# A change to a kernel

A Trainium2 kernel in raw Bass. Each change is traced through the code before it is run; then its result is given, and at the end why.

## The inputs

From the reference program:

~~~python
D_MODEL = 1024
BATCH = 1
SEQ = 256
DEPTH = 2
GRID_W = 64
CTX_LEN = 256
MIX_WIDTH = D_MODEL
A_WIDTH = MIX_WIDTH // 2
B_WIDTH = MIX_WIDTH - A_WIDTH
SHORT_CONV_W = 3
CONFORMER_CONV_W = 31
AB_IN = 3 * A_WIDTH + 2 * B_WIDTH
C_HEAD_DIM = 64
C_V_DIM = 2 * C_HEAD_DIM
C_HEADS = (MIX_WIDTH // 2) // C_V_DIM
C_QK = C_HEADS * 2 * C_HEAD_DIM
C_V = C_HEADS * C_V_DIM
HY_WIDTH = MIX_WIDTH - C_V
CD_IN = 2 * C_QK + C_V + 3 * HY_WIDTH
Q_BLOCK = 128
ROPE_THETA = 10000.0
HY_BANDS = 16
HY_EMB = 2 * HY_BANDS + 1
HY_ORDER = 64
HY_MIN_DECAY = math.log(1e-2) / 1.5
HY_MAX_DECAY = math.log(1e-2) / 0.3
N_EXPERTS = 16
EXPERT_FF = 1024
EC_CAPACITY = 2
NORM_EPS = 1e-6
SUBLN_EPS = 1e-5
NA_HEADS = 8
NA_HEAD_DIM = 64
NA_WIN_ROWS = 8
NA_WIN_COLS = 16
NA_QCOL_BLOCK = NA_WIN_COLS
NA_KCOL_BLOCK = 2 * NA_WIN_COLS
SW_HEADS = 8
SW_KV_HEADS = 2
SW_HEAD_DIM = 64
SW_WINDOW = 128
SW_BLOCK = 128
REL_BUCKETS = 32
REL_MAX_DIST = 128
D_FF = 2816
N_BRANCHES = 2
EPS = 1e-6
NEG = -1e30
def setup_inputs(seed=0):
    out = dict(first_inputs(seed))
    for name, value in second_inputs(seed + 1).items():
        if name != "x":
            out[name + "_2"] = value
    return out
def setup_inputs(seed=0):
    import zlib
    import numpy as np
    out = dict(_drawn_inputs(seed))
    spreads = {}
    factors = {'conv_b_bias': 7.278,
     'ln_b_g': 2.731,
     'ln_b_b': 8.0,
     'g_q': 4.969,
     'g_k': 5.701,
     'lam_q2': 8.0,
     'lam_k2': 6.277,
     'g_subln': 3.351,
     'hf_b1': 3.569,
     'hf_freq': 4.902,
     'hf_b2': 2.731,
     'mix_norm_2': 3.719,
     'b_gate_2': 8.0,
     'na_q_norm_2': 8.0,
     'na_k_norm_2': 8.0,
     'na_rpb_2': 4.141,
     'sw_q_norm_2': 8.0,
     'sw_k_norm_2': 8.0,
     'sw_sink_2': 8.0,
     't5_rel_table_2': 8.0}
    for name, (base, spread) in spreads.items():
        noise = np.random.default_rng([zlib.crc32(name.encode()), seed]).standard_normal(out[name].shape)
        drawn = base * np.exp(spread * noise) if base else spread * noise
        out[name] = jnp.asarray(drawn.astype(out[name].dtype))
    for name, factor in factors.items():
        out[name] = (out[name] * factor).astype(out[name].dtype)
    return out
~~~

## The kernel

This version passes the check below. Parts that the changes do not touch are left out, as marked.

~~~python
import math
import numpy as np
import concourse.bass as bass
from concourse import mybir
F32 = mybir.dt.float32
ACT = mybir.ActivationFunctionType
ALU = mybir.AluOpType
AX = mybir.AxisListType
P = 128
D = 1024
KB = D // P
T = 256
NS = 2
# ... lines 14 to 17 left out
NE, CAP = 16, 32
# ... lines 19 to 22 left out
GRID = 64
# ... lines 24 to 35 left out
    at, out = 0, {}
# ... lines 37 to 47 left out
KEPT, NKEPT = columns(("ident", P), ("ones", P), ("halves", P), ("rope_swap", P), ("slot_no", CAP))
# ... lines 49 to 79 left out
def kept_constants():
    halves = np.kron(np.eye(2), np.ones((DH, DH)))
# ... lines 82 to 85 left out
    return np.concatenate([np.eye(P), np.ones((P, P)), halves, swap, slot_no], axis=1).astype(np.float32)
# ... lines 87 to 98 left out
def middle_constants():
# ... lines 100 to 102 left out
    row, col = (tok // GRID).astype(f32), (tok % GRID).astype(f32)
    f = np.arange(P) % DH
    ang = np.where((f < 32)[:, None], row[None], col[None]).astype(f32) * inv[f % 16][:, None]
# ... lines 106 to 121 left out
class Signal:
    def __init__(self, nc, name, known, unit=1):
        self.name, self.unit, self.n = name, unit, 0
        self.sem = nc.alloc_semaphore(name)
        self.known, self.table = known.get(name), {}
    def up(self, key=None, steps=1):
        self.n += steps * self.unit
        if key is not None:
            assert key not in self.table, key
            self.table[key] = self.n
        return self.sem, steps * self.unit
    def at(self, key):
        return self.sem, 1 if self.known is None else self.known[key]
    def now(self):
        return self.sem, self.n
class Engine:
    def __init__(self, eng):
        self.eng, self.seen = eng, {}
    def wait_ge(self, sem, value):
        if value > self.seen.get(sem.name, 0):
            self.seen[sem.name] = value
            self.eng.wait_ge(sem, value)
class Box:
    pass
def chunk_plan(a):
    plan = []
    def add(name, src):
        plan.append((name, src, src.shape[0] // P))
# ... lines 150 to 158 stand in the diff
                for q in range(KB // 2):
                    rows = w[l, e, :, 2 * P * q:2 * P * (q + 1)] if (e, which) == (NE - 1, 2) else w[l, e, 2 * P * q:2 * P * (q + 1), :]
                    add(("expert", l, e, which, q), rows)
    column = lambda g, j: a["w_in_ab"][0][:, AW * AB_COLUMN[g] + P * j:AW * AB_COLUMN[g] + P * j + P]
    step = lambda kind, j: add(("in_ab", kind, j), np.concatenate([column(g, j) for g in AB_GROUPS[kind]], axis=1))
    for c in range(KB // 2):
        for h in range(2):
            add(("ada_columns", h, c), a["w_ada"][0, :, D * h + 256 * c:D * h + 256 * c + 256])
        if c < FIRST_STEPS:
            step(*AB_STEPS[c])
    for n, (kind, j) in enumerate(AB_STEPS):
        if n >= FIRST_STEPS:
            step(kind, j)
        for l, pair, q in AB_QUARTERS[n] if n >= FIRST_STEPS else []:
            ada_quarter(l, pair, q)
        if n == FIRST_STEPS - 1:
            for l, pair, q in sum(AB_QUARTERS[:FIRST_STEPS], []):
                ada_quarter(l, pair, q)
    for jp in dict.fromkeys(j // 2 for j in AB_OUT_ORDER):
# ... lines 178 to 194 stand in the diff
        for c in range(FB // 2):
            add(("gate", l, n, c), gate[:, 256 * c:256 * c + 256])
            add(("up", l, n, c), up[:, 256 * c:256 * c + 256])
        for c in range(FB // 2):
            add(("down", l, n, c), down[256 * c:256 * c + 256, :])
    for l in range(LAYERS):
        ffn(l, 1)
        for c in (0, 1, 2, 3, 6, 7, 8, 4, 5, *range(9, 17)):
            add(("in_2", l, c), a["w_in_2"][l][:, 256 * c:256 * c + 256])
        for n, w in (("na", a["w_branch_na_2"]), ("sw", a["w_branch_sw_2"])):
            for c in range(2):
                add(("branch", l, n, c), w[l][:, 512 * c:512 * c + 512])
        for c in range(KB // 2):
# ... lines 208 to 213 stand in the diff
_QUARTERS = [(l, pair, q) for l, pair in ((0, 1), (0, 2), (1, 0)) for q in range(KB // 2)]
AB_QUARTERS = [_QUARTERS[n:n + 1] for n in range(4)] + [_QUARTERS[n:n + 2] for n in range(4, 12, 2)]
CONVS = ((0, 0), (0, 1), (1, 0), (1, 1), (0, 2), (1, 2))
def conv_chunk(c, n):
    return 1536 + (512, 1024, 0)[n] + 256 * c
WEIGHT_SUMS = (4, 5)
PRODUCTS = ((0, 1, 2), (3, 4, 5))
FIRST_BANK, TURN_BANK = 6, 7
# ... lines 222 to 245 left out
def pack_stream(plan):
    out = np.empty((len(plan), P * SLOT), np.float32)
    for i, n in transfers(plan):
        to = out[i:i + n].reshape(P, n, SLOT)
        for c, (_, src, k) in enumerate(plan[i:i + n]):
            to[:, c] = src.reshape(k, P, -1).transpose(1, 0, 2).reshape(P, SLOT)
    return out.reshape(-1)
def memory(nc):
    M = Box()
# ... lines 255 to 265 left out
        at = top[0]
# ... lines 267 to 276 left out
    M.ring = [hold(f"ring{s}", 2 * SLOT) for s in range(SLOTS // 2)]
    M.H, M.U = hold("hidden", NS, KB, T), hold("normed", NS, KB, T)
    M.vec, M.kept = hold("vectors", NVEC), hold("kept", NKEPT)
    M.lvec = hold("layer_vectors", LAYERS, NLVEC)
    M.sinks = hold("sinks", LAYERS, SW_H)
    modulation = top[0]
    M.MOD = hold("modulation", 2, 6, KB, NS)
    M.FOLD = hold("folded_gains", 2, 2, KB, NS)
    M.small = hold("small", 256)
    M.cond = M.small.rearrange("p (k m) -> p k m", k=KB)
    M.eps = hold("epsilons", 2)
    arena = top[0]
    assert arena + 4 * ARENA <= nc.sbuf_usable_end
    M.banks = [nc.alloc_psum_tensor(f"bank{b}", [P, 512], F32) for b in range(8)]
    end1 = ARENA - NMIDDLE - 2048 - TT * 2 * T
    far = Carve(end1, ARENA)
    M.dft, M.HF = far("dft", TT, 2 * T), far("filter_freq", 4, AW)
    M.COS, M.SIN = far("cos", T), far("sin", T)
    at = far.at
    M.idft, M.htok = far("idft", 4, T), Carve(at, ARENA)("hf_taps", TT, AW)
    ab = M.ab = Box()
    c = Carve(0, end1)
    M.ada_row, M.ada_turned = c("ada_row", 512), c("ada_turned", 2, 32)
# ... lines 300 to 312 left out
    ab.ones = ab.mean[:, 0:P]
    ab.decay = ab.Y[:, JB:JB + TT, :]
    M.moe = []
    for l in range(2):
        m = Box()
        S = NS - l
        m.streams = tuple(range(S))
        n = 2 * S * KB * NE + 2 * S * NE + 16
        c = Carve(end1 - n, end1)
        m.WR, m.shift, m.groups = c(f"moe{l}_router", S, KB, 2, NE), c(f"moe{l}_shift", S * NE), c(f"moe{l}_groups", S * NE)
        m.root, m.rinv = c(f"moe{l}_root", 8), c(f"moe{l}_rinv", 8)
        m.U2T = (M.U if S == NS else M.U[:, 0:1]).rearrange("p s k t -> p (s k t)").rearrange("p (b d) -> p b d", d=D)
# ... lines 325 to 331 left out
        at = -(-third.at // 8) * 8
# ... lines 333 to 336 left out
        m.YG = (last if l else third)(f"moe{l}_results", S, D)
# ... lines 338 to 340 left out
        if l:
            m.ada_row, m.ada_turned = last("ada_late_row", 2 * P), last("ada_late_turned", 2 * 4 * NS)
        c = Carve(at, at + 2048)
        m.W0, m.W1, m.mask, m.cum, m.ones_row = (c(f"moe{l}_{n}", T) for n in ("top0", "top1", "mask", "cum", "ones"))
# ... lines 345 to 347 left out
    M.more_ring = {0: [[chunk("ring_filter_freq", end1 + TT * 2 * T), chunk("ring_pads", -(-low // 8) * 8)],
                       [chunk("ring_z", -(-low // 8) * 8 + SLOT), chunk("ring_filter", -(-high // 8) * 8)]],
                   1: [[put("ring_low", arena + 4 * n, 2 * SLOT)], [put("ring_high", arena + 4 * (n + 2 * SLOT), 2 * SLOT)],
                       [put("ring_far", arena + 4 * end1, 2 * SLOT)],
                       [M.H[:, 1].rearrange("p k t -> p (k t)"), M.U[:, 1].rearrange("p k t -> p (k t)")]]}
# ... lines 353 to 357 left out
    cd.Q, cd.K, cd.V = c("cd_q", HEADS, T), c("cd_k", HEADS, NS * T), c("cd_v", NS * TT, HEADS * P)
# ... lines 359 to 368 left out
    M.squares = {"moe0": ab.sq, "moe1": m.SG.rearrange("p (n t) -> p n t", n=2), "cd": cd.sq}
    cd.last_sq = [M.moe[0].SG, cd.sq[:, 1], cd.sq[:, 0]]
    M.squares_sum = {"moe0": ab.SG, "moe1": m.HT.rearrange("p a b -> p (a b)")[:, 0:T], "cd": cd.rinv}
# ... lines 372 to 399 left out
    y.sq = spare[:, 0:1024].rearrange("p (n t) -> p n t", n=2)
    y.sq8, y.sq8_heads = M.H[:, 1], heads[:, 0:KB * T].rearrange("p (n t) -> p n t", t=T)
    y.hid = spare[:, 0:512].rearrange("p (t n) -> p t n", t=TT)
    y.SC = [spare[:, 512 * n:512 * n + 512].rearrange("p (t k) -> p t k", t=TT) for n in range(2)]
    y.PT = [spare[:, 1024 + 512 * n:1536 + 512 * n].rearrange("p (k q) -> p k q", k=TT) for n in range(2)]
    y.t1 = [y.KA[:, 2 * n:2 * n + 2, :] for n in range(2)]
    y.g8, y.stats = [M.small[:, 2 * l:2 * l + 2] for l in range(LAYERS)], M.small[:, 16:16 + 16 * 8]
    y.rinv_t = M.small[:, 144:144 + TT]
# ... lines 408 to 420 stand in the diff
SWAP_BANK = {"k": (6, 7, 6, 7), "q": (6, 7, 4, 5)}
def vec_of(M):
    def vec(name, i=0, n=1):
        at = VEC[name][0] + i
        return M.vec[:, at:at + n]
    return vec
def kept_of(M, name):
    at, n = KEPT[name]
# ... lines 429 to 431 left out
        at = LVEC[name][0] + i
# ... lines 433 to 446 left out
    S = Box()
    S.tensor = Signal(nc, "tensor_done", known)
    S.scalar = Signal(nc, "scalar_done", known)
    S.vector = Signal(nc, "vector_done", known)
    S.pool = Signal(nc, "pool_done", known)
    S.chunk = Signal(nc, "chunk_free", known)
    S.landed = [Signal(nc, f"landed{s}", known, 16) for s in range(SLOTS + 12)]
    S.into = {n: Signal(nc, f"in_{n}", known, 16) for n in
              ("vectors", "kept", "x", "ctx", "filter", "decay", "dft", "middle", "idft", "layers", "late", "sw_bias", "na_bias")}
    S.distance = Signal(nc, "out_distance", known, 16)
    S.sent = Signal(nc, "out_sent", known, 16)
    return S
class Ring:
    def __init__(self, plan, M, S):
        self.plan, self.S = plan, S
        self.index = {name: i for i, (name, _, _) in enumerate(plan)}
# ... lines 463 to 466 left out
        at = lambda *name: self.index[name] // 2
        come = self.come = [at("expert", 0, 0, 0, 0), at("expert", 1, 0, 0, 0) + 2]
        go = [at("expert", 0, NE // 2, 0, 0), at("gate", 0, 1, 0)]
        waiting, self.place, self.before = list(range(own)), {}, {}
        last = {}
        for p in range(-(-len(plan) // 2)):
# ... lines 473 to 479 left out
            self.place[p], self.before[p] = x, last.get(x)
# ... lines 481 to 483 left out
        at = i % 2
# ... lines 485 to 488 left out
        before = self.before[i // 2]
# ... lines 490 to 493 left out
    def tile(self, name):
        i = self.index[name]
        return self.slots(i, 1)[0][0].rearrange("p (k n) -> p k n", k=self.plan[i][2])
# ... lines 497 to 545 left out
def tensor_program(nc, M, S, ring):
    pe = Engine(nc.tensor)
    done, V, A, I = S.tensor, S.vector, S.scalar, S.into
    vec, bank = vec_of(M), M.banks
    ident, ones, halves, swap = (kept_of(M, n) for n in ("ident", "ones", "halves", "rope_swap"))
    U = M.U
    def mm(o, lhsT, rhs, start, stop):
        return nc.tensor.matmul(o, lhsT, rhs, start=start, stop=stop, skip_group_check=True)
    def turn(o, x):
        return nc.tensor.transpose(o, x, ident[0:x.shape[0], 0:x.shape[0]])
    def sum_of_squares(name, l, b, squares):
        pe.wait_ge(*V.at((name, l, "squares")))
        mm(bank[b][:, 0:T], ones, squares[:, 0, :], True, True).then_inc(*done.up((name, l, "sum")))
    def ada_columns(c):
        pe.wait_ge(*A.at("cond"))
# ... lines 561 to 565 left out
        for k in range(KB):
            for j in range(4):
                ins = mm(bank[6][32 * j:32 * j + 32, P * c:P * c + P], M.cond[:, k, :], tiles[j // 2][:, k, P * (j % 2):P * (j % 2) + P],
                         k == 0, k == KB - 1)
        ins.then_inc(*(done.up(("ada_column", c)) if c else ring.free(("ada_columns", 1, 0), 2)))
    def ada_columns_turn(c):
# ... lines 572 to 574 left out
        turn(bank[7][:, P * c:P * c + P], M.ada_row[:, P * c:P * c + P]).then_inc(*done.up(("ada_column_turned", c)))
    def ada_part(l, pair, q, used=None):
        if q == 0:
            pe.wait_ge(*A.at(("ada_row",) + ((l, pair - 1) if pair else (l - 1, 2)) if (l, pair) != (0, 1) else ("ada_column", KB // 2 - 1)))
        tiles = [ring.tile(("ada", l, pair, h, q)) for h in range(2)]
        for h in range(2):
            pe.wait_ge(*ring.landed(("ada", l, pair, h, q)))
        for kk in range(2):
            k = 2 * q + kk
            for j in range(4):
                ins = mm(bank[ADA_BANKS[l, pair][0]][32 * j:32 * j + 32, :], M.cond[:, k, :], tiles[j // 2][:, kk, 512 * (j % 2):512 * (j % 2) + 512],
                         k == 0, k == KB - 1)
                if used and (kk, j) == (0, 0):
                    ins.then_inc(*ring.free(*used))
        ins.then_inc(*ring.free(("ada", l, pair, 1, q), 2))
    def ada_turn(l, pair):
        pe.wait_ge(*A.at(("ada_row", l, pair)))
        for c in range(4):
            ins = turn(bank[ADA_BANKS[l, pair][1]][:, P * c:P * c + P], M.ada_row[:, P * c:P * c + P])
# ... lines 594 to 605 stand in the diff
        pe.wait_ge(*A.at(("section_row", sec)))
        for c in range(2):
            ins = turn(bank[b][:, at + P * c:at + P * c + P], row[:, P * c:P * c + P])
        ins.then_inc(*done.up(("section_turn", sec)))
    def filter_step(n):
        ab = M.ab
        if n < 2:
            w, x, rows = ((ab.fw1, ab.z, 33), (ab.fw2, ab.hid, 64))[n]
# ... lines 614 to 636 left out
    def square_sums_of(squares, S_, b, last):
        for t in range(TT):
            for i in range(S_):
                c = t * S_ + i
                ins = mm(bank[b][:, c:c + 1], squares[:, T * i + P * t:T * i + P * t + P], ones[:, 0:1], (c, last) == (0, False), last)
        return ins
    def square_sums(tag, S_, b):
        pe.wait_ge(*S.pool.at((tag, "squares", KB - 2)))
        square_sums_of(M.squares_sum[tag], S_, b, False)
        pe.wait_ge(*A.at((tag, "square", KB - 1)))
        square_sums_of(M.squares[tag][:, (KB - 1) % 2], S_, b, True).then_inc(*done.up((tag, "sum")))
    def route(l, tag, k):
# ... lines 649 to 656 stand in the diff
        if k % together == together - 1:
            for n in range(4):
                kk, i = k - k % together + n // S_, n % S_
                ins = mm(bank[0][32 * n:32 * n + 32, 0:T], m.WR[:, i, kk].rearrange("p w e -> p (w e)"), M.H[:, i, kk, :], kk < together, k == KB - 1)
            ins.then_inc(*done.up((f"moe{l}", "routed", k)))
        if k == KB - 1:
            square_sums(f"moe{l}", NS - l, 2)
            pe.wait_ge(*A.at((f"moe{l}", "logits")))
# ... lines 665 to 669 left out
        elif l == 0:
            pe.wait_ge(*A.at(("ada_turned", 1, 0)))
# ... lines 672 to 675 left out
    def project_back(l, tag, kind, rhs, w, order):
        for c in range(KB // 2):
# ... lines 678 to 680 left out
            for half in range(2):
                n = 2 * c + half
                b = BACK_BANKS[tag][n % 4]
                if n >= 4:
                    pe.wait_ge(*V.at((tag, "back", n - 4)))
                for i, k in enumerate(order):
                    if tag == "ab" and n == 0:
                        pe.wait_ge(*(A.at(("y_b", k - JB)) if k >= JB else V.at(("y_a", k))))
                    if tag == "cd" and n == 0:
                        pe.wait_ge(*V.at(("hyena_gated", k - HEADS) if k >= HEADS else ("attended", k)))
                    ins = mm(bank[b][:, 0:w], tile[:, k, P * half:P * half + P], rhs[:, k, :], i == 0, i == KB - 1)
# ... lines 692 to 697 stand in the diff
        pe.wait_ge(*V.at("pads_zero"))
        for n in range(6):
            ins = mm(bank[4][:, 0:T], ab.PB[:, 0, 0:P], ab.PA[:, 0, 0:T], n == 0, n == 5)
        ins.then_inc(*done.up("zeros"))
        pe.wait_ge(*V.at("ones"))
        for s in range(NS):
            for i in range(JB):
                pe.wait_ge(*(V if s else A).at(("ab", "square", s, i)))
                for half in range(2):
                    ins = mm(bank[5 - s][:, 0:T], ab.ones, ab.first_sq[:, s, i, T * half:T * half + T], (i, half) == (0, 0), (i, half) == (JB - 1, 1))
# ... lines 708 to 745 left out
        for n, (kind, j) in enumerate(AB_STEPS):
# ... lines 747 to 759 left out
            if n >= FIRST_STEPS - 1:
                for i, quarter in enumerate(AB_QUARTERS[n] if n >= FIRST_STEPS else sum(AB_QUARTERS[:FIRST_STEPS], [])):
                    ada_part(*quarter, (("ada_columns", 1, KB // 2 - 1), 4) if (n, i) == (FIRST_STEPS - 1, 0) else None)
        for n, j in enumerate(AB_OUT_ORDER):
# ... lines 764 to 767 left out
            if n == 0:
                ada_turn(*AB_PAIRS[len(AB_STEPS) - 1])
                pe.wait_ge(*S.pool.at(("ln_total", JB - 1)))
                mm(bank[4][:, :], ones, ab.sum, True, True).then_inc(*done.up("ln_mean"))
            if n == 1:
                pe.wait_ge(*V.at(("filter_taps", TT - 1)))
                pe.wait_ge(*S.pool.at(("ln_squares", JB - 1)))
                mm(bank[5][:, :], ones, ab.sum, True, True).then_inc(*done.up("ln_sum"))
        pe.wait_ge(*A.at("ln_root"))
        pe.wait_ge(*V.at(("centred", 0)))
        project_back(0, "ab", "out_ab", ab.Y, 512, (*range(JB, KB), *range(JB)))
    def moe(l):
        m, S_ = M.moe[l], NS - l
# ... lines 781 to 805 stand in the diff
            pe.wait_ge(*V.at((tag, "hot_w", g)))
            for i in range(S_):
                for t in range(TT):
                    ins = turn(bank[GATHER[0]][:, (2 * i + t) * P:(2 * i + t + 1) * P], m.OH[:, 2 * i + t, :])
            ins.then_inc(*done.up((tag, "scatter", g)))
        XE = m.XE
        GATE, UP, TURN, DOWN, OUT = 0, 1, 3, 4, 5
        GATHER = (2, 5, 6, 7)
        def gather(g, q):
# ... lines 815 to 827 left out
        def into(g, e, which, q):
# ... lines 829 to 833 left out
            for kk in range(2):
                k = 2 * q + kk
                pe.wait_ge(*(V if q % 2 else A).at((tag, "gathered", g, k)))
                for half in range(2):
                    ins = mm(bank[(GATE, UP)[which]][64 * half:64 * half + 64, :], XE[:, k, e, :], w[:, kk, 512 * half:512 * half + 512],
                             k == 0, k == KB - 1)
            ins.then_inc(*ring.free(name))
        def down(g, e, q):
# ... lines 842 to 844 left out
            for kk in range(2):
                k = 2 * q + kk
                half, c = divmod(k, 4)
                for oh in range(2):
                    ins = mm(bank[DOWN][64 * oh:64 * oh + 64, :], m.HT[:, c, 64 * half:64 * half + 64],
                             w[:, kk, 512 * oh:512 * oh + 512], k == 0, k == KB - 1)
# ... lines 851 to 871 left out
        for g in range(NE // EG):
            for e in range(EG):
# ... lines 874 to 892 left out
                if (l, g, e) == (0, 0, 0):
                    pe.wait_ge(*A.at(("ada_turned", 1, 1)))
# ... lines 895 to 920 left out
    def mixer_cd():
        cd = M.cd
        section_part(4, 0)
        pe.wait_ge(*S.pool.at(("cd", "squares", CD_FIRST - 1)))
        square_sums_of(M.squares_sum["cd"], NS, 0, False)
        section_part(4, 1)
        pe.wait_ge(*V.at(("cd", "squares")))
        square_sums_of(cd.last_sq[2], NS, 0, True).then_inc(*done.up(("cd", "sum")))
        section_part(4, 2)
        section_part(4, 3)
        pe.wait_ge(*V.at(("cd", "diagonal")))
        mm(bank[5][:, :], ones, flat(cd.diag), True, True).then_inc(*done.up(("cd", "rinv")))
# ... lines 933 to 955 left out
        for h in range(HEADS):
# ... lines 957 to 959 left out
            if h == 0:
                section_turn(4)
                pe.wait_ge(*V.at("lambda_products"))
                mm(bank[7][:, 0:2], ones, cd.lam[:, 0:2], True, True).then_inc(*done.up("lambda_sums"))
# ... lines 964 to 1022 left out
        def sub_sum(h):
            pe.wait_ge(*A.at(("sub_square", h)))
            mm(bank[5][:, T:2 * T], ones, cd.Y[:, h, :], True, True).then_inc(*done.up(("sub_sum", h)))
# ... lines 1026 to 1091 left out
    def layer(l, rest):
# ... lines 1093 to 1109 left out
        def ffn(n, squares, between=None):
# ... lines 1111 to 1158 left out
            def first_group(gate, up, first, x, z, w, s, t):
# ... lines 1160 to 1189 left out
                for tt in range(TT):
                    ins = mm(bank[TURN_BANK][:, tt:tt + 1], squares[:, 0, P * tt:P * tt + P], ones[:, 0:1], True, True)
# ... lines 1192 to 1223 left out
            for c in range(last):
# ... lines 1225 to 1228 left out
                for what, b in DOWN.items():
                    if c == 0:
                        key = {0: ("x", groups - 1), 1: ("z", groups - 1), 2: ("w", groups - 1)}.get(b, ("w", groups - 2))
# ... lines 1232 to 1262 left out
        before = None
# ... lines 1264 to 1402 left out
def scalar_program(nc, a, M, S, ring):
    act = Engine(nc.scalar)
    done, V, TE, I = S.scalar, S.vector, S.tensor, S.into
    vec, bank = vec_of(M), M.banks
# ... lines 1407 to 1412 left out
    def shifted(tag, l, n, streams):
        for k in range(KB):
            for s in streams:
                act.wait_ge(*V.at((tag, "scaled", k, s)))
                nc.scalar.activation(U[:, s, k, :], U[:, s, k, :], ACT.Identity,
                                     bias=M.MOD[:, l, 3 * n, k, s:s + 1]).then_inc(*done.up((tag, "normed", k, s)))
    def ada_row(l, pair):
        act.wait_ge(*S.chunk.at(("ada", l, pair, 1, KB // 2 - 1)))
        nc.scalar.copy(M.ada_row, bank[ADA_BANKS[l, pair][0]][:, :]).then_inc(*done.up(("ada_row", l, pair)))
    def ada_turned(l, pair):
        act.wait_ge(*TE.at(("ada_turn", l, pair)))
        if 3 * l + pair >= 2:
            act.wait_ge(*V.at(("ada",) + divmod(3 * l + pair - 2, 3)))
# ... lines 1426 to 1433 stand in the diff
        nc.scalar.copy(turned.rearrange("p (c j s) -> p c j s", c=2, j=4),
                       bank[b][:, at:at + 2 * P].rearrange("p (c j m) -> p c j m", c=2, j=4)[:, :, :, 0:NS]).then_inc(*done.up(("section_turned", sec)))
    def sine(n):
        ab = M.ab
        act.wait_ge(*V.at(("sine", n)))
        if n:
            act.wait_ge(*TE.at(("filter", 1)))
        nc.scalar.activation(ab.hid[0:64, :], ab.arg[0:64, :], ACT.Sin).then_inc(*done.up(("sine", n)))
    def filter_freq(f):
        act.wait_ge(*TE.at(("filter", 3, f)))
        nc.scalar.copy(M.HF[:, f, :], bank[5 + f % 2][:, :]).then_inc(*done.up(("filter_freq", f)))
    def mixer_ab():
# ... lines 1446 to 1453 left out
        nc.scalar.activation(M.cond[:, :, 0], vec("c", 0, KB), ACT.Silu).then_inc(*done.up())
        nc.scalar.activation(M.cond[:, :, 1], vec("c_ctx", 0, KB), ACT.Silu).then_inc(*done.up("cond"))
# ... lines 1456 to 1459 left out
        for s in range(NS):
            act.wait_ge(*TE.at(("ab", "sum", s)))
            root(("ab", "root", s), ab.rinv[:, s * T:s * T + T], bank[5 - s][:, 0:T], 1.0 / D, MAIN)
        turned = M.ada_turned[:, 0, :].rearrange("p (c j s) -> p c j s", c=KB // 2, j=4)
        for c in range(KB // 2):
            act.wait_ge(*(TE.at(("ada_column", c)) if c else S.chunk.at(("ada_columns", 1, 0))))
            nc.scalar.copy(M.ada_row[:, P * c:P * c + P], bank[6][:, P * c:P * c + P]).then_inc(*done.up(("ada_column", c)))
            act.wait_ge(*TE.at(("ada_column_turned", c)))
            nc.scalar.copy(turned[:, c], bank[7][:, P * c:P * c + P].rearrange("p (j m) -> p j m", j=4)[:, :, 0:NS]).then_inc(*done.up(("ada_column_turned", c)))
# ... lines 1469 to 1485 left out
        for n, (kind, j) in enumerate(AB_STEPS):
# ... lines 1487 to 1491 left out
            else:
                if j:
                    act.wait_ge(*V.at(("pad_a", j - 1)))
                nc.scalar.copy(ab.GI, bank[step_banks("conv", j)[0]][:, :]).then_inc(*done.up(("gate_in", j)))
            if FILTER_AFTER.get(n - 1, 2) < 2:
                sine(FILTER_AFTER[n - 1])
            if n - 1 in AB_PAIRS:
                ada_turned(*AB_PAIRS[n - 1])
            if n in AB_PAIRS:
                ada_row(*AB_PAIRS[n])
# ... lines 1502 to 1508 left out
        ada_turned(*AB_PAIRS[len(AB_STEPS) - 1])
# ... lines 1510 to 1513 left out
    def square(tag, k, streams):
        n = len(streams)
# ... lines 1516 to 1519 left out
        before = k - 3 if own else k - 2
# ... lines 1521 to 1523 left out
    def moe(l, before):
        m, S_ = M.moe[l], NS - l
        tag = f"moe{l}"
        def tokens(k):
            act.wait_ge(*TE.at((tag, "tokens", k)))
            nc.scalar.copy(m.U2T[:, :, P * k:P * k + P], bank[6 + k % 2][:, 0:2 * S_ * P].rearrange("p (b d) -> p b d", d=P)).then_inc(*done.up((tag, "tokens", k)))
        for k in range(KB):
            act.wait_ge(*V.at((before, "back", k)))
            square(tag, k, m.streams)
            if k == KB - 1:
                act.wait_ge(*TE.at((tag, "routed", k)))
                nc.scalar.copy(m.logits, bank[0][:, 0:T]).then_inc(*done.up((tag, "logits")))
# ... lines 1536 to 1538 left out
        root((tag, "root"), m.root[:, 0:TT * S_], bank[2][:, 0:TT * S_], 1.0 / D, MAIN)
# ... lines 1540 to 1542 left out
        if l == 0:
            ada_row(1, 1)
        else:
            section_row(5)
            section_turned(5)
        def scatter(g):
            act.wait_ge(*TE.at((tag, "scatter", g)))
            nc.scalar.copy(m.SW, bank[2][:, 0:S_ * T]).then_inc(*done.up((tag, "scatter", g)))
        def last_down():
# ... lines 1552 to 1554 left out
            for q in range(KB // 2):
                act.wait_ge(*S.chunk.at(("expert", l, NE - 1, 2, q)))
                for i in range(S_):
                    ins = nc.scalar.copy(m.YG[CAP * e:CAP * e + CAP, i, 2 * P * q:2 * P * q + P], bank[4 - q % 2][CAP * i:CAP * i + CAP, 0:P])
# ... lines 1559 to 1563 left out
        for g in range(NE // EG):
# ... lines 1565 to 1572 left out
            for e in range(EG):
# ... lines 1574 to 1577 left out
                if (l, g, e) == (0, 0, 0):
                    ada_turned(1, 1)
# ... lines 1580 to 1585 left out
                for i in range(S_):
                    ins = nc.scalar.copy(m.YG[CAP * e:CAP * e + CAP, i, 0:512], bank[4][CAP * i:CAP * i + CAP, :])
# ... lines 1588 to 1594 left out
    def mixer_cd():
# ... lines 1596 to 1600 left out
        root(("cd", "root"), cd.root, bank[0][:, 0:NS * TT], 1.0 / D, MAIN)
        shifted("cd", 1, 0, (0, 1))
        section_row(4)
        def copy_head(what, h, dst, n):
            act.wait_ge(*(S.chunk.at(("in_cd", (512 if what == "k" else 0) + 256 * (h // 2))) if h % 2 else TE.at((what, "product", h))))
            nc.scalar.copy(dst[:, h, :], bank[h][:, 0:n]).then_inc(*done.up((what, "copied", h)))
# ... lines 1607 to 1619 left out
        act.wait_ge(*V.at(("ada", 1, 2)))
# ... lines 1621 to 1627 left out
        def short_conv(c, n):
# ... lines 1629 to 1631 left out
            nc.scalar.copy(cd.pad[:, :, 1:T + 1], bank[6 + i % 2][:, :].rearrange("p (c t) -> p c t", c=2)).then_inc(*done.up(("conv", c, n)))
# ... lines 1633 to 1637 left out
        def turned(h, qt):
# ... lines 1639 to 1641 left out
            nc.scalar.copy(cd.PT[:, :, P * qt:P * qt + P], bank[4][:, :].rearrange("p (k q) -> p k q", k=4)).then_inc(*done.up(("turned", h, qt)))
# ... lines 1643 to 1648 left out
        def product_turned():
            for t in range(TT):
                act.wait_ge(*TE.at(("product_t", t)))
                nc.scalar.copy(cd.UT[:, t, :], bank[t][:, :]).then_inc(*done.up(("product_t", t)))
# ... lines 1653 to 1679 left out
    def layer(l):
# ... lines 1681 to 1690 left out
        def ffn(n):
            tag = f"ffn{n}"
            groups = FB // 2
            def turned(c):
                act.wait_ge(*TE.at((tag, l, "turned", c)))
                nc.scalar.copy(flat(y.HID[:, 2 * c:2 * c + 2, :]), bank[TURN_BANK][:, :]).then_inc(*done.up((tag, l, "hidden", c)))
            for c in range(groups):
# ... lines 1698 to 1700 left out
                nc.scalar.copy(y.first, bank[first_bank(c)][:, 0:T]).then_inc(*done.up((tag, l, "first", c)))
                if c == 0:
                    act.wait_ge(*TE.at((tag, l, "sum")))
                    root((tag, l, "root"), y.rinv_t, bank[TURN_BANK][:, 0:TT], 1.0 / D, MAIN)
                if (l, n, c) == (0, 1, 3):
                    act.wait_ge(*TE.at("distance"))
                    nc.scalar.copy(y.dist[0:SW_H, :], bank[TURN_BANK][0:SW_H, :]).then_inc(*done.up("distance"))
# ... lines 1708 to 1718 left out
            nc.scalar.copy(y.back[0], bank[DOWN["A11 B11"]][:, :]).then_inc(*done.up((tag, l, "back")))
# ... lines 1720 to 1723 left out
        root(("mix", l, "root"), y.rinv, bank[7][:, 0:T], 1.0 / D, MAIN)
# ... lines 1725 to 1753 left out
        def turned(m):
            for i in range(2):
# ... lines 1756 to 1758 left out
                nc.scalar.copy(reversed_queries(flat(y.PT[i])), bank[2 + i][:, :].rearrange("p (n q) -> p n q", q=P)).then_inc(*done.up(("turned_2", l, m, i)))
        def values(m):
            act.wait_ge(*TE.at(("values_2", l, m)))
            nc.scalar.copy(y.OUT2[:, m, :], bank[6][:, 0:T]).then_inc(*done.up(("out_2", l, m)))
# ... lines 1763 to 1780 left out
def vector_program(nc, M, S, ring):
    dve = Engine(nc.vector)
    done, A, TE, I = S.vector, S.scalar, S.tensor, S.into
    v = nc.vector
    vec, bank = vec_of(M), M.banks
    H, U = M.H, M.U
    def scaled(tag, l, n, streams, rinv):
        for k in range(KB):
            for i, s in enumerate(streams):
# ... lines 1790 to 1795 left out
    def ada(l, pair):
        turned = turned_of(M, l, pair)
        dve.wait_ge(*A.at(("ada_turned", l, pair)))
        for j in range(4):
            sec, k = 2 * pair + j // 2, 4 * (j % 2)
            bias = vec("b_ada", (l * 6 + sec) * KB + k, 4).rearrange("p (k o) -> p k o", o=1).broadcast_to([P, 4, NS])
            ins = v.tensor_tensor(M.MOD[:, l, sec, k:k + 4, :], turned[:, :, j, :], bias, ALU.add)
            ins.then_inc(*done.up(("ada", l, pair) if j == 3 else None))
    def section(sec):
        turned = section_of(M, sec)[3].rearrange("p (c j s) -> p j c s", c=2, j=4)
        dve.wait_ge(*A.at(("section_turned", sec)))
        bias = vec("b_ada", (6 + sec) * KB, KB).rearrange("p (j c o) -> p j c o", c=2, o=1).broadcast_to([P, 4, 2, NS])
        to = M.MOD[:, 1, sec].rearrange("p (j c) s -> p j c s", c=2)
        v.tensor_tensor(to, turned, bias, ALU.add).then_inc(*done.up(("ada", 1, 2) if sec == 4 else ("ada_late",)))
    def fold(l, n):
        g = vec("g_ffn" if n else "g_mix", l * KB, KB)
        dve.wait_ge(*done.at(("ada", l, 2 if n else 0)))
# ... lines 1813 to 1837 left out
            t = n - 2
            dve.wait_ge(*I["decay"].at("all"))
            dve.wait_ge(*TE.at(("filter", 2, t)))
            v.tensor_tensor(M.htok[:, t, :], bank[5][:, :], ab.decay[:, t, :], ALU.mult).then_inc(*done.up(("filter_taps", t)))
    def back(tag, kind, l, streams):
        for n in range(KB):
            c, half = divmod(n, 2)
            dve.wait_ge(*(S.chunk.at((kind, c)) if half else TE.at((tag, "back", n))))
            for i, s in enumerate(streams):
                ins = v.scalar_tensor_tensor(out=H[:, s, n, :], in0=bank[BACK_BANKS[tag][n % 4]][:, i * T:i * T + T], scalar=M.MOD[:, l, 2, n, s:s + 1],
                                             in1=H[:, s, n, :], op0=ALU.mult, op1=ALU.add)
                ins.then_inc(*done.up((tag, "back", n) if s == streams[-1] else None))
    def mixer_ab():
        ab = M.ab
        v.memset(M.eps[:, 0:1], EPS).then_inc(*done.up())
        v.memset(M.eps[:, 1:2], SUB_EPS).then_inc(*done.up("eps"))
        v.memset(M.cond, 0.0).then_inc(*done.up("cond_zero"))
        v.memset(ab.PA, 0.0).then_inc(*done.up())
        v.memset(ab.PB, 0.0).then_inc(*done.up("pads_zero"))
        v.memset(ab.ones, 1.0).then_inc(*done.up("ones"))
        dve.wait_ge(*I["ctx"].at("all"))
        for i in range(JB):
            x = flat(H[:, 1, 2 * i:2 * i + 2, :])
            v.tensor_tensor(ab.first_sq[:, 1, i, :], x, x, ALU.mult).then_inc(*done.up(("ab", "square", 1, i)))
# ... lines 1862 to 1867 left out
        turned = M.ada_turned[:, 0, :].rearrange("p (c h k s) -> p c h k s", c=KB // 2, h=2, k=2)
        bias = vec("b_ada", 0, 2 * KB).rearrange("p (h k o) -> p h k o", h=2, o=1)
        for c in range(KB // 2):
# ... lines 1871 to 1875 left out
            v.tensor_tensor(M.MOD[:, 0, 0:2, ks, :], turned[:, c], bias[:, :, ks, :].broadcast_to([P, 2, 2, NS]),
                            ALU.add).then_inc(*done.up(("ada", 0, 0) if c == KB // 2 - 1 else None))
# ... lines 1878 to 1913 left out
        for n, (kind, j) in enumerate(AB_STEPS):
# ... lines 1915 to 1923 left out
            if n - 1 in AB_PAIRS:
                ada(*AB_PAIRS[n - 1])
# ... lines 1926 to 1939 left out
        ada(*AB_PAIRS[len(AB_STEPS) - 1])
# ... lines 1941 to 1945 left out
    def router_weights(l):
# ... lines 1947 to 1949 left out
        one = m.groups.rearrange("p (s e) -> p s e", s=len(m.streams))
# ... lines 1951 to 1954 left out
                v.tensor_tensor(one, one if g > 1 else rows[:, 0:1], rows[:, g:g + 1], ALU.add).then_inc(*done.up((f"moe{l}", "groups") if g == 3 else None))
                dve.wait_ge(*done.now())
        for s in m.streams:
            for n, x in enumerate((M.FOLD[:, l, 1, :, s], M.MOD[:, l, 3, :, s])):
                x = x.rearrange("p (k o) -> p k o", o=1).broadcast_to([P, KB, NE])
                last = (s, n) == (m.streams[-1], 1)
                v.tensor_tensor(m.WR[:, s, :, n, :], w, x, ALU.mult).then_inc(*done.up((f"moe{l}", "weights") if last else None))
    def moe(l):
        m, S_ = M.moe[l], NS - l
# ... lines 1964 to 1970 stand in the diff
        spread = lambda x: x.rearrange("p (a o) -> p a o", o=1).broadcast_to([P, TT * S_, NE])
        rinv = m.rinv[:, 0:TT * S_]
        dve.wait_ge(*A.at((tag, "root")))
        v.reciprocal(rinv, m.root[:, 0:TT * S_]).then_inc(*done.up())
        dve.wait_ge(*done.now())
        dve.wait_ge(*TE.at((tag, "logits")))
        v.tensor_tensor(m.tmp, logits, spread(rinv), ALU.mult).then_inc(*done.up())
        dve.wait_ge(*done.now())
        by_token = m.tmp.rearrange("p (t s) e -> p t (s e)", t=TT)
        v.tensor_tensor(by_token, by_token, wide(m.shift, TT), ALU.add).then_inc(*done.up())
# ... lines 1981 to 1992 left out
        for _ in range(CAP // 8):
            dve.wait_ge(*done.now())
            v.max(m.m8[0:R, :], src[0:R, :]).then_inc(*done.up())
            dve.wait_ge(*done.now())
            v.match_replace(dst[0:R, :], m.m8[0:R, :], src[0:R, :], -1.0).then_inc(*done.up())
            src, dst, spare = dst, spare, dst
        dve.wait_ge(*done.now())
        v.tensor_scalar(m.mask[0:R, :], src[0:R, :], 0.0, None, ALU.is_lt).then_inc(*done.up())
        dve.wait_ge(*done.now())
        v.tensor_tensor_scan(m.cum[0:R, :], m.ones_row[0:R, :], m.mask[0:R, :], 0.0, ALU.mult, ALU.add).then_inc(*done.up())
        dve.wait_ge(*done.now())
        v.tensor_tensor(m.cum[0:R, :], m.cum[0:R, :], m.mask[0:R, :], ALU.mult).then_inc(*done.up((tag, "slots")))
        dve.wait_ge(*TE.at((tag, "slots")))
        v.tensor_copy(m.POS.rearrange("p t r -> p (t r)"), bank[4][:, 0:TT * R]).then_inc(*done.up((tag, "places")))
# ... lines 2007 to 2047 left out
        def out(g, n):
# ... lines 2049 to 2051 left out
            for i, s in enumerate(m.streams):
# ... lines 2053 to 2057 left out
        for g in range(NE // EG):
            gathered(g)
            hot_weighted(g)
            if g == 0:
                section(5) if l else ada(1, 1)
# ... lines 2063 to 2230 left out
        at = LVEC[name + "_norm"][0]
# ... lines 2232 to 2234 left out
        at = LVEC[name + "_norm"][0] + 4 * half
# ... lines 2236 to 2246 left out
    def layer(l):
# ... lines 2248 to 2265 left out
        def ffn(n):
# ... lines 2267 to 2280 left out
            def pair(b):
                return bank[b][:, :].rearrange("p (n t) -> p n t", n=2)
            def first_sums(c):
# ... lines 2284 to 2287 left out
                v.tensor_tensor(y.C1, pair(PRODUCTS[c % 2][0]), wide(y.first, 2), ALU.add).then_inc(*done.up((tag, l, "x", c)))
            def more_sums(c):
# ... lines 2290 to 2294 left out
                v.tensor_tensor(y.C2, pair(b), wide(y.C1[:, 1, :], 2), ALU.add).then_inc(*done.up())
                dve.wait_ge(*done.now())
                v.tensor_tensor(y.C22, y.C2[:, 0, :], bank[b][:, T:2 * T], ALU.add).then_inc(*done.up((tag, l, "z", c)))
            def last_sums(c):
                dve.wait_ge(*S.chunk.at(("up", l, n, c)))
                dve.wait_ge(*done.now())
                v.tensor_tensor(y.C2, y.C2, pair(PRODUCTS[c % 2][2]), ALU.add).then_inc(*done.up((tag, l, "w", c)))
# ... lines 2302 to 2375 left out
            def add(to, x, what, key=None):
                w = product_of(what)
                dve.wait_ge(*done.now())
                v.tensor_tensor(to, x, w, ALU.add).then_inc(*done.up(key))
# ... lines 2380 to 2517 left out
    done, V, A, TE, I = S.pool, S.vector, S.scalar, S.tensor, S.into
# ... lines 2519 to 2529 left out
        gate, up, tw = ring.tile(("gate", l, n, 0)), ring.tile(("up", l, n, 0)), y.TW[0]
# ... lines 2531 to 2582 left out
    M, S = memory(nc), signals(nc, known)
    ring = Ring(plan, M, S)
# ... lines 2585 to 2604 left out
def kernel(**inputs):
# ... lines 2606 to 2608 left out
    def build(known):
# ... lines 2610 to 2612 left out
        out = nc.dram_tensor("out", (D, T), F32, kind="ExternalOutput").ap()
        return nc, program(nc, args, out, plan, known)
    _, known = build({})
    nc, _ = build(known)
    r = run_bass_kernel_spmd(nc, [{f"in_{n}": v for n, v in arrays.items()}], core_ids=[0])
    return np.ascontiguousarray(r.results[0]["out"].T)[None]
~~~

## The check

Each version is built for the chip and then run in the instruction-level simulator with its race detector on. The run must end, and the outputs must be finite and agree with the reference within bounds. A version can fail by a data race, a semaphore race, a deadlock, NaN or inf, wrong values, a read of memory that it has not written, or a refusal by the build. The simulator fills memory that was never written with NaN and refuses most reads of bytes that still belong to an earlier tile. The race detector takes semaphore waits and drains, with what follows from them, as order. Queue order serves between TensorE's matmuls and transposes, except in the row-tile case below; on another engine it does not order a compute instruction's write after an earlier compute instruction's read, whatever the distance. It also counts as data races, when nothing orders them, two engines on one PSUM bank and 32-partition quadrant, reads included; two matmuls from different row tiles of one tiling mode into one bank and quadrant; and two Pool instructions in which different Q7 cores both read or both write the same 16 partitions, the cores being counted from each operand's start partition. A wait on an engine's compute instruction covers its earlier compute instructions. Most reads of SBUF or PSUM bytes last written under another tensor's name are refused, padding included.

## Change 1, to the kernel above

~~~diff
--- before.py
+++ after.py
@@ -150,9 +150,6 @@
     def ada_quarter(l, pair, q):
         for h in range(2):
             add(("ada", l, pair, h, q), a["w_ada"][l, 2 * P * q:2 * P * (q + 1), D * (2 * pair + h):D * (2 * pair + h + 1)])
-    def ada(l, pair):
-        for q in range(KB // 2):
-            ada_quarter(l, pair, q)
     def experts(l):
         for e in range(NE):
             for which, w in enumerate((a["w_gate"], a["w_up"], a["w_down"])):
@@ -178,17 +175,23 @@
         add(("in_ab", "out", jp), np.concatenate([column("gate_out", 2 * jp + jj) for jj in range(2)], axis=1))
     for c in range(KB // 2):
         add(("out_ab", c), a["w_out_ab"][0][:, 256 * c:256 * c + 256])
-    ada(1, 1)
-    def ada_section(l, sec):
-        for q in range(KB // 2):
-            add(("ada_section", l, sec, q), a["w_ada"][l, 2 * P * q:2 * P * (q + 1), D * sec:D * sec + D])
+        for q in LATE_QUARTERS.get(c, ()):
+            ada_quarter(1, 1, q)
+    def ada_section_quarter(l, sec, q):
+        add(("ada_section", l, sec, q), a["w_ada"][l, 2 * P * q:2 * P * (q + 1), D * sec:D * sec + D])
+    for q in WINDOW_QUARTERS:
+        ada_quarter(1, 1, q)
     experts(0)
-    ada_section(1, 4)
+    for q in range(KB // 2):
+        ada_section_quarter(1, 4, q)
     for c0 in (512, 768, 0, 256, 1024, 1280, *(conv_chunk(*x) for x in CONVS)):
         add(("in_cd", c0), a["w_in_cd"][0][:, c0:c0 + 256])
     for c in range(KB // 2):
         add(("out_cd", c), a["w_out_cd"][0][:, 256 * c:256 * c + 256])
-    ada_section(1, 5)
+        for q in LATE_QUARTERS.get(c, ()):
+            ada_section_quarter(1, 5, q)
+    for q in WINDOW_QUARTERS:
+        ada_section_quarter(1, 5, q)
     experts(1)
     def ffn(l, n):
         gate, up, down = (a[f"ffn{n}_w_{x}_2"][l] for x in ("gate", "up", "down"))
@@ -208,6 +211,7 @@
             add(("out_2", l, c), a["w_out_2"][l][:, 256 * c:256 * c + 256])
         ffn(l, 2)
     return plan
+LATE_QUARTERS, WINDOW_QUARTERS = {1: (0, 1)}, (2, 3)
 AB_GROUPS = {"glu": ("glu_g", "glu_a"), "conv": ("gate_in", "val")}
 AB_STEPS = (("glu", 0), ("conv", 0), ("glu", 1), ("glu", 2), ("conv", 1), ("glu", 3), ("conv", 2), ("conv", 3))
 FIRST_STEPS = 2
@@ -408,13 +412,13 @@
     return M
 def section_of(M, sec):
     if sec == 4:
-        return 2, (3, 0), M.ada_row[:, 0:2 * P], M.ada_turned[:, 1, 0:8 * NS]
-    return 3, (3, 2 * P), M.moe[1].ada_row, M.moe[1].ada_turned
+        return (2, 0), (3, 0), M.ada_row[:, 0:2 * P], M.ada_turned[:, 1, 0:8 * NS]
+    return (1, T), (3, 2 * P), M.moe[1].ada_row, M.moe[1].ada_turned
 def turned_of(M, l, pair):
     return M.ada_turned[:, (3 * l + pair) % 2, :].rearrange("p (c j s) -> p c j s", c=4, j=4)
 BACK_BANKS = {"ab": (4, 5, 1, 2), "cd": (2, 3, 4, 5)}
 CD_FIRST = KB - 3
-SHIFT_BANK = (3, 1)
+SHIFT_AT = ((0, T), (1, 0))
 ADA_BANKS = {(l, pair): (6, 7) for l, pair in ((0, 1), (0, 2), (1, 0))} | {(1, 1): (3, 4)}
 SPECTRUM_BANK = {0: 2, 2: 3, 1: 0, 3: 1}
 TIME_BANK = (6, 0, 1, 7)
@@ -594,12 +598,12 @@
         ins.then_inc(*done.up(("ada_turn", l, pair)))
     def section_part(sec, q):
         name = ("ada_section", 1, sec, q)
-        tile, b = ring.tile(name), section_of(M, sec)[0]
+        tile, (b, at) = ring.tile(name), section_of(M, sec)[0]
         pe.wait_ge(*ring.landed(name))
         for kk in range(2):
             k = 2 * q + kk
             for j in range(4):
-                ins = mm(bank[b][32 * j:32 * j + 32, 0:2 * P], M.cond[:, k, :], tile[:, kk, 2 * P * j:2 * P * j + 2 * P], k == 0, k == KB - 1)
+                ins = mm(bank[b][32 * j:32 * j + 32, at:at + 2 * P], M.cond[:, k, :], tile[:, kk, 2 * P * j:2 * P * j + 2 * P], k == 0, k == KB - 1)
         ins.then_inc(*ring.free(name))
     def section_turn(sec):
         _, (b, at), row, _ = section_of(M, sec)
@@ -649,8 +653,9 @@
         m, S_ = M.moe[l], NS - l
         if k == 0:
             pe.wait_ge(*V.at((f"moe{l}", "weights")))
+            b, at = SHIFT_AT[l]
             for kk in range(KB):
-                ins = mm(bank[SHIFT_BANK[l]][:, 0:S_ * NE], ones, m.WR[:, :, kk, 1, :], kk == 0, kk == KB - 1)
+                ins = mm(bank[b][:, at:at + S_ * NE], ones, m.WR[:, :, kk, 1, :], kk == 0, kk == KB - 1)
             ins.then_inc(*done.up((f"moe{l}", "shift")))
         pe.wait_ge(*V.at((tag, "back", k)))
         together = 4 // S_
@@ -692,6 +697,8 @@
                     if n and i == KB // 2:
                         route(l, tag, n - 1)
                 ins.then_inc(*(ring.free(name) if half else done.up((tag, "back", n))))
+            for q in LATE_QUARTERS.get(c, ()):
+                section_part(5, q) if l else ada_part(1, 1, q)
         route(l, tag, KB - 1)
     def mixer_ab():
         ab = M.ab
@@ -781,25 +788,21 @@
         R = S_ * NE
         tag = f"moe{l}"
         if l == 0:
-            pe.wait_ge(*V.at((tag, "shift")))
-            ada_part(1, 1, 0)
+            ada_part(1, 1, 2)
         pe.wait_ge(*V.at((tag, "affinity")))
         for t in range(TT):
             ins = turn(bank[5][0:R, P * t:P * t + P], m.AF[:, t, :])
         ins.then_inc(*done.up((tag, "affinity")))
         if l == 0:
-            ada_part(1, 1, 1)
-            ada_part(1, 1, 2)
+            ada_part(1, 1, 3)
         else:
-            for q in range(KB // 2):
+            for q in WINDOW_QUARTERS:
                 section_part(5, q)
         pe.wait_ge(*V.at((tag, "slots")))
         for t in range(TT):
             ins = turn(bank[4][:, R * t:R * t + R], m.cum[0:R, P * t:P * t + P])
         ins.then_inc(*done.up((tag, "slots")))
-        if l == 0:
-            ada_part(1, 1, 3)
-        else:
+        if l:
             section_turn(5)
         pe.wait_ge(*A.at((tag, "tokens", KB - 1)))
         def scatter(g):
@@ -1426,8 +1429,8 @@
         nc.scalar.copy(turned_of(M, l, pair), bank[ADA_BANKS[l, pair][1]][:, :].rearrange("p (c j m) -> p c j m", c=4, j=4)[:, :, :, 0:NS]).then_inc(*done.up(("ada_turned", l, pair)))
     def section_row(sec):
         act.wait_ge(*S.chunk.at(("ada_section", 1, sec, KB // 2 - 1)))
-        b, _, row, _ = section_of(M, sec)
-        nc.scalar.copy(row, bank[b][:, 0:2 * P]).then_inc(*done.up(("section_row", sec)))
+        (b, at), _, row, _ = section_of(M, sec)
+        nc.scalar.copy(row, bank[b][:, at:at + 2 * P]).then_inc(*done.up(("section_row", sec)))
     def section_turned(sec):
         act.wait_ge(*TE.at(("section_turn", sec)))
         _, (b, at), _, turned = section_of(M, sec)
@@ -1964,7 +1967,8 @@
         R = S_ * NE
         tag = f"moe{l}"
         dve.wait_ge(*TE.at((tag, "shift")))
-        v.tensor_copy(m.shift, bank[SHIFT_BANK[l]][:, 0:R]).then_inc(*done.up((tag, "shift")))
+        b, at = SHIFT_AT[l]
+        v.tensor_copy(m.shift, bank[b][:, at:at + R]).then_inc(*done.up((tag, "shift")))
         v.memset(m.ones_row, 1.0).then_inc(*done.up())
         logits = bank[4][:, 0:TT * S_ * NE].rearrange("p (a e) -> p a e", e=NE)
         af = m.AF.rearrange("p t (s e) -> p (t s) e", e=NE)
~~~

### Trace

1. Hunks in order.
 - Plan: helper `ada` removed. `ada_quarter(1,1,q)` for q 0,1 now follows `out_ab` chunk 1, and q 2,3 follow chunk 3. Section 5 gets the same split around `out_cd`. Section 4 only takes a new helper name.
 - Constants: `LATE_QUARTERS = {1: (0, 1)}`, `WINDOW_QUARTERS = (2, 3)`.
 - `section_of`: the accumulator becomes (bank, column): section 4 at (2,0), section 5 at (1,256), formerly bank 3.
 - `SHIFT_AT`: layer 0 shift moves from bank 3 to bank 0 at column 256; layer 1 stays in bank 1 at column 0.
 - `section_part`, `route`: use these offsets.
 - `project_back`: the late quarters are issued after c = 1.
 - Tensor `moe`: quarters reduced to 2 and 3; the wait on V `(tag,"shift")` is removed.
 - `section_row` and the Vector shift copy: new offsets.

2. Stream order against consumption. The plan gives out_ab 0,1; ada q0 h0,h1; q1 h0,h1; out_ab 2,3; ada q2 h0,h1; q3 h0,h1. TensorE frees `out_ab` 1 at n=3, half=1, then runs `ada_part(1,1,0)` and `ada_part(1,1,1)`, each freeing two chunks, then n=4. The remainder is `out_ab` 2, 3, then quarters 2 and 3 in `moe(0)`. The orders agree. Four chunks are inserted between even positions, so the parity used by `index // 2` stays; the cd side inserts two single chunks after two, and parity stays too. The total is unchanged, so `come` keeps its indices. Part of the placement code is left out, but nothing printed is upset.

3. Can the early `ada_part(1,1,0)` block for ever? It waits on A `("ada_row",1,0)`. ScalarE issues `ada_row(*AB_PAIRS[n])` inside the AB steps and `ada_turned(*AB_PAIRS[len(AB_STEPS)-1])` after them. TensorE itself already ran `ada_turn(*AB_PAIRS[len(AB_STEPS) - 1])` in `mixer_ab`, which waits on the same kind of row. No cycle appears here.

4. Does the bank 3 group of pair (1,1) survive? It writes `bank[3][32*j:32*j+32, :]` with start at k=0 and stop at k=7, now spread from c=1 of the AB projection to `moe(0)`. Back banks for ab are 4,5,1,2; routing uses bank 0, square sums bank 2, tokens banks 6 and 7, affinity bank 5, slots bank 4. The old shift in bank 3 would have cleared or been overwritten, but it has moved away. ScalarE reads bank 3 only after `S.chunk.at(("ada",1,1,1,3))`. The partial sum is intact. Earlier readers of bank 3 in the AB steps are in left-out lines.

5. Layer 1, bank 1. `route(1,"cd",0)` runs during n=1 and puts shift in `bank[1][:, 0:16]`, eight matmuls, start at kk=0 and stop at kk=7. Section 5 q=0 comes after n=3; its start clears written bits in bank 1, but the shift group is complete and the data stays, as the Trainium skill's PSUM page says that only bits are cleared. Section columns 256:512 are disjoint from 0:16. Then come q=1 in the projection and q=2,3 in the window.

6. Does the Vector shift copy of layer 1 overlap section 5 matmuls? Quarters 0 and 1 precede n=7 on TensorE, and Vector passes `back` n=7 only after `S.chunk.at((kind, 3))`, so both are finished. Quarters 2 and 3 follow `pe.wait_ge(*V.at((tag, "affinity")))`, and affinity is later than shift on Vector. Both sides are ordered. Cd back banks 2,3,4,5 explain leaving bank 3. `section_turn(5)` waits on the row read before any expert writes UP (bank 1). Layer 1 closes.

7. Layer 0, bank 0, TensorE alone. Shift goes to `bank[0][:, 256:288]`, all four quadrants, at k=0. At k=1, `together` = 2, and four matmuls write `bank[0][32*n:32*n+32, 0:256]` with `kk < together`, so start is true; bits are cleared, but shift is already complete and its columns are untouched. At k=3, 5 and 7 they accumulate. Values are sound on one engine.

8. Layer 0, bank 0, against Vector. The reader is `dve.wait_ge(*TE.at((tag, "shift")))` then `v.tensor_copy(m.shift, bank[b][:, at:at + R])`, that is bank 0, all 128 partitions, columns 256:288. The shift key was signalled back in `route` k=0, so it says nothing of later matmuls. Where does Vector stand? After `back` with n=7, whose preceding wait was the free of `out_ab` 3, raised at the end of the n=7 matmuls. `route(0,"ab",6)` was issued inside n=7, so routed matmuls for k=1, 3, 5 are covered.

9. The k=7 routed matmuls: TensorE does `pe.wait_ge(*V.at((tag, "back", k)))` with k=7, then since 7 % 2 == 1 writes `bank[0][32*n:..., 0:T]` for n 0 to 3. Vector signals back 7 and its next printed work is the shift copy. Both are released by the same event, and neither waits for the other. Could the order come from elsewhere? TensorE's later waits on V affinity stand after these matmuls; Vector's later waits on TE `logits` stand after the copy. The caller lines between `back` and `moe` on Vector are left out. The printed start of `moe` carries no wait on `routed`. Could the copy run before `back`? Even then nothing orders it against routed matmuls at k=1 unless V back 1 follows it, and the printed placement in `moe(l)` is after the block anyway.

10. A second party in that bank: ScalarE does `act.wait_ge(*TE.at((tag, "routed", k)))` then `nc.scalar.copy(m.logits, bank[0][:, 0:T])`. It waits on V `(before,"back",7)` and on TE, not on V shift. So the Vector read and the ScalarE read of bank 0 are unordered too. Disjoint columns do not help: the Trainium skill's PSUM page counts any two different engines on one bank and quadrant, reads included, as a collision. The former bank 3 kept shift away from both.

11. Removed wait on V `(tag,"shift")`: it protected bank 3 from `ada_part` q=0. With shift out of bank 3 it is not needed for that, and it stood after `route` anyway, so it never guarded bank 0. One more place: shift writes bank 0 at k=0 after only V weights, earlier than routing used to; its earlier readers are left out.

12. Weighing. Stream order, banks 1 and 3, and offsets hold. The layer 0 shift copy in bank 0 lies unordered against the k=7 routed matmuls and the ScalarE logits read, on every schedule the printed waits allow. Values would probably stay right in a simulator, so the race detector should be the first to object. The forecast is a PSUM bank race in layer 0; the residual doubt is an unseen wait in the caller on Vector.

Verdict before the run: it fails with a data race (chance of passing: 8 in 100).

### Result

The version failed with a data race.

~~~text
PsumBankConflict: PSUM bank conflict (core 0): PE WRITE(bank0) and the earlier DVE READ(bank0) both use PSUM bank 0, partitions 0-31, and nothing orders them: the earlier instruction is DVE instruction #254 and engine PE is only synchronized with DVE instructions through #253.
Prior Instruction I-10510 : DVE TensorCopy out=[dt.float32@moe0_shift_91_set:[[32, 128], [1, 32]]] in=[dt.float32@bank0_set+256:[[512, 128], [1, 32]]]  update:S[vector_done]++1
Current Instruction I-1808 :  PE Matmult wait:S[vector_done]>=253 out=[dt.float32@bank0_set:[[512, 32], [1, 256]]] in=[dt.float32@hidden_55_set+1536:[[4096, 128], [1, 256]], dt.float32@moe0_router_90_set+192:[[512, 128], [1, 32]]] start_tensor_calc=False stop_tensor_calc=True tile_size=(128, 32) tile_position=(0, 0) 
~~~

## Trying a fix

Step 9 found it: DVE #254 is layer 0's shift copy from bank 0, +256; PE I-1808, waiting only for vector_done 253, is the first k = 7 routed matmul (+1536, +192). TensorE must wait for that copy there, which also orders step 10's ScalarE read.

~~~diff
--- before.py
+++ after.py
@@ -661,4 +661,6 @@
         together = 4 // S_
         if k % together == together - 1:
+            if (l, k) == (0, KB - 1):
+                pe.wait_ge(*V.at((f"moe{l}", "shift")))
             for n in range(4):
                 kk, i = k - k % together + n // S_, n % S_
~~~

The copy needs only the shift matmuls of k = 0, and as instruction 254 it follows back 7 directly, so the new wait should close no cycle. Routed matmuls 1, 3 and 5 precede back 7, and ScalarE's logits read waits for routed 7, now after the copy. No count or space changes. The remaining risk is a fault further on, in the window quarters or in layer 1's bank 1, which the first stop hid. Chance of passing: 87 in 100.

The patched version passed the check.

The run confirms that the added wait closes no cycle and shows no further fault of layer 0 or layer 1 that the check can find; the patched version was not run on a chip. The patch cures the fault and keeps all of the change's early quarters. It gives up only the overlap of the copy with the k = 7 routed matmuls, which the bank forbids. "TensorE must wait for that copy there" is too strong: another bank, or a copy made and waited for earlier, would also cure the fault.

## Why change 1 failed

The deciding rule is the check's own: two engines on one PSUM bank and 32-partition quadrant need an order, whatever the columns, reads included. Before the change the shift sums of layer 0 lay in bank 3, apart from routing's bank 0, and TensorE waited on V `(tag, "shift")` before its first `ada_part(1, 1, 0)` there. A chip would be harmed when the two overlap: the Trainium skill's PSUM page measures a collision error, with colliding reads returning wrong data.

The trace in hindsight. The forecast was right. Steps 8 and 9 decided it, and both hold: the first supplied the read, the second the missing order. The message settles step 9's doubt about left-out caller lines. Step 10's second pair, the ScalarE logits read against the shift copy, is not named by the message; in the patched version it is ordered too, since that read waits for the k = 7 routed matmuls. Step 3's freedom from a cycle and step 11's earlier bank 0 readers rested partly on left-out lines; the message says nothing of them, but the patched version keeps those accesses and passed.

To carry over. When a small PSUM result moves into another bank, compare its writer and its readers with every other engine's accesses to that bank and quadrant, earlier and later, whatever the columns, and check that each pair is ordered. A wait that is to supply the order must cover the access itself and not merely the instruction before it.
